# A change to a kernel

A Trainium2 kernel in raw Bass. Each change is traced through the code before it is run; then its result is given, and at the end why.

## The inputs

From the reference program:

~~~python
D_MODEL = 2048
BATCH = 1
SEQ = 256
DEPTH = 2
DEC_BATCH = 8
DEC_SEQ = 4
PAST_LEN = 1024
PAGE_SIZE = 128
D_A = D_MODEL // 2
A_GROUPS = 8
A_CHUNK = 128
B_HEADS = 8
B_HEAD_DIM = (D_MODEL // 2) // B_HEADS
D_B = B_HEADS * B_HEAD_DIM
MOBA_BLOCK = 256
MOBA_TOPK = 3
Q_BLOCK = 128
D_C = D_MODEL
CONV_W = 31
N_AB = (DEPTH + 1) // 2
N_CONV = DEPTH // 2
EPS = 1e-6
NEG = -1e30
kernel_name = 'hybrid_chunkmlp_moba_conformer_decode_step'
_drawn_inputs = setup_inputs
def setup_inputs(seed: int = 0) -> dict:
    key = jax.random.key(seed)
    ks = jax.random.split(key, 32)
    f = jnp.float32
    n_pages = PAST_LEN // PAGE_SIZE
    n_phys = (DEC_BATCH * n_pages * 5) // 4
    nrm = lambda k, s, sc: jax.random.normal(k, s, f) * sc
    d_ab_in = 3 * D_A + 4 * D_B
    perm = jax.random.permutation(ks[5], n_phys)[:DEC_BATCH * n_pages]
    return {
        'x_prompt': nrm(ks[0], (BATCH, SEQ, D_MODEL), 1.0),
        'x_sample': nrm(ks[1], (DEC_BATCH, DEC_SEQ, D_MODEL), 1.0),
        'cache_b_k': nrm(ks[2], (N_AB, n_phys, PAGE_SIZE, B_HEADS, B_HEAD_DIM), 1.0),
        'cache_b_v': nrm(ks[3], (N_AB, n_phys, PAGE_SIZE, B_HEADS, B_HEAD_DIM), 1.0),
        'state_c_conv': nrm(ks[4], (N_CONV, DEC_BATCH, CONV_W - 1, D_C), 0.5),
        'page_table': perm.reshape(DEC_BATCH, n_pages).astype(jnp.int32),
        'c_prompt': nrm(ks[6], (BATCH, D_MODEL), 1.0),
        'c_sample': nrm(ks[7], (DEC_BATCH, D_MODEL), 1.0),
        'ada_w': nrm(ks[8], (DEPTH, D_MODEL, 3 * D_MODEL), 0.5 * D_MODEL ** -0.5),
        'ada_b': nrm(ks[9], (DEPTH, 3 * D_MODEL), 0.01),
        'norm_g': 1.0 + nrm(ks[10], (DEPTH, D_MODEL), 0.05),
        'ab_w_in': nrm(ks[11], (N_AB, D_MODEL, d_ab_in), D_MODEL ** -0.5),
        'a_ln_g': 1.0 + nrm(ks[12], (N_AB, D_A), 0.05),
        'a_ln_b': nrm(ks[13], (N_AB, D_A), 0.05),
        'a_ws': nrm(ks[14], (N_AB, A_GROUPS, A_CHUNK, A_CHUNK), A_CHUNK ** -0.5),
        'a_bs': 1.0 + nrm(ks[15], (N_AB, A_GROUPS, A_CHUNK), 0.1),
        'ab_w_out': nrm(ks[16], (N_AB, D_A + D_B, D_MODEL), (D_A + D_B) ** -0.5),
        'c_w_in': nrm(ks[17], (N_CONV, D_MODEL, 3 * D_C), D_MODEL ** -0.5),
        'c_conv_w': nrm(ks[18], (N_CONV, CONV_W, D_C), CONV_W ** -0.5),
        'c_conv_b': nrm(ks[19], (N_CONV, D_C), 0.01),
        'c_ln_g': 1.0 + nrm(ks[20], (N_CONV, D_C), 0.05),
        'c_ln_b': nrm(ks[21], (N_CONV, D_C), 0.05),
        'c_w_out': nrm(ks[22], (N_CONV, D_C, D_MODEL), D_C ** -0.5),
        'final_norm_g': 1.0 + nrm(ks[23], (D_MODEL,), 0.05),
    }
def setup_inputs(seed=0):
    import zlib
    import numpy as np
    out = dict(_drawn_inputs(seed))
    spreads = {}
    factors = {'ada_b': 3.653, 'a_bs': 5.728, 'c_conv_b': 8.0, 'c_ln_g': 8.0, 'c_ln_b': 8.0}
    for name, (base, spread) in spreads.items():
        noise = np.random.default_rng([zlib.crc32(name.encode()), seed]).standard_normal(out[name].shape)
        drawn = base * np.exp(spread * noise) if base else spread * noise
        out[name] = __import__('jax').numpy.asarray(drawn.astype(out[name].dtype))
    for name, factor in factors.items():
        out[name] = (out[name] * factor).astype(out[name].dtype)
    return out
~~~

## The kernel

This version passes the check below. Parts that the changes do not touch are left out, as marked.

~~~python
from contextlib import ExitStack
import concourse.bass as bass
from concourse import mybir
F32 = mybir.dt.float32
F32R = mybir.dt.float32r
I32 = mybir.dt.int32
ACT = mybir.ActivationFunctionType
ALU = mybir.AluOpType
AX = mybir.AxisListType
P = 128
D = 2048
KC = D // P
SEQ = 256
NS, DS = 8, 4
SR0 = SEQ
R = SEQ + NS * DS
HEADS, HD = 8, 128
DA = 1024
GC = DA // P
# ... lines 20 to 23 left out
CW = 31
HALO = CW - 1
NC9 = 1 + NS
EPS = 1e-6
# ... lines 28 to 30 left out
PAIRS_QKV, PAIRS_REST, PAIRS_OUT, PAIRS_AB, PAIRS_Z = 12, 16, 8, 16, 8
# ... lines 32 to 44 left out
EXPOS = HALO + DS
def trunk(nc, x_prompt, x_sample, cache_k, cache_v, state_conv, page_table, c_prompt, c_sample, ada_w, ada_b,
# ... lines 47 to 56 left out
    xp_v = x_prompt[0]
    xs_v = x_sample.rearrange("s i d -> (s i) d")
# ... lines 59 to 65 left out
    with ExitStack() as ctx:
        def sb(name, shape, dt=F32):
            return ctx.enter_context(nc.sbuf_tensor(name, shape, dt))
        def sem(name):
            return ctx.enter_context(nc.semaphore(name))
        XT = sb("XT", [P, KC, R])
# ... lines 72 to 74 left out
        ACTS = sb("ACTS", [P, NACT])
        WRAW = sb("WRAW", [P, 4, 4, 256])
        WHI = sb("WHI", [P, 4, 4, 256], F32R)
        WLO = sb("WLO", [P, 4, 4, 256], F32R)
        XR = sb("XR", [P, 4, 2048])
        CT = sb("CT", [P, KC, 32])
        ADA = sb("ADA", [P, 48, NC9])
        VT = sb("VT", [P, 208])
        IDENT = sb("IDENT", [P, P])
        ONES = sb("ONES", [P, P])
        SCR = sb("SCR", [P, 3 * R])
        CWT = sb("CWT", [P, KC, CW])
        RT = sb("RT", [P, 4])
        PS = ctx.enter_context(nc.psum_tensor("PS", [P, 8, 512], F32))
        ACC = [0, 1, 2, 3]
        M0, M1, M2, M3 = 4, 5, 6, 7
        RB = SCR[:, 0:R]
        SQ = [SCR[:, R:2 * R], SCR[:, 2 * R:3 * R]]
        ADAS = SCR[:, R:R + 512]
        PTAB = SCR[0:1, R + 512:R + 576].bitcast(I32)
        RZ = SCR[:, 0:2]
        V_NORM = VT[:, 0:32]
# ... lines 97 to 100 left out
        def A(lo, n, parts=P):
            return ACTS[0:parts, lo:lo + n]
        def chunks(first, n):
            return A(first * R, n * R).rearrange("p (c r) -> p c r", r=R)
        Q, K, V = chunks(0, 8), chunks(8, 8), chunks(16, 8)
        ZB, U, VA, ZA = chunks(24, 8), chunks(32, 8), chunks(40, 8), chunks(48, 8)
# ... lines 107 to 113 stand in the diff
        KROW = [A(o, DA), A(o + 1024, DA), A(o + 2048, DA, 32)]
        VROW = [A(o + 3072, DA), A(o + 4096, DA)]
        PMASK = A(o + 5120, 384)
        PP = [A(o + 5504, 384), A(o + 5888, 384)]
        PPT = [A(o + 6272, 384), A(o + 6656, 384)]
        PST = A(o + 7040, 16)
        KT = [A(o, 4096).rearrange("p (b j h n) -> p b j h n", b=2, j=4, h=2),
              WRAW[:].rearrange("p c k n -> p (c k n)").rearrange("p (b j h n) -> p b j h n", b=2, j=4, h=2)]
        QM = A(o + 4096, 2048).rearrange("p (s h c) -> p s h c", s=NS, h=HEADS)
        SROW = A(o + 6144, 1152)
        BIAS = A(o + 7296, 1024)
        KSM = A(o + 8320, 512)
# ... lines 126 to 138 left out
        OROW = A(16 * R + 1024, DA)
        PTS = A(16 * R + 2048, 256).rearrange("p (t c) -> p t c", t=2)
        WST = A(8 * R, 1024).rearrange("p (g t) -> p g t", g=GC)
        WSROW = A(8 * R + 1024, 1024).rearrange("p (g t) -> p g t", g=GC)
        W4 = A(8 * R + 2048, 128)
        VAROW = A(16 * R, 2048).rearrange("p (c n) -> p c n", c=2)
        BSB = A(24 * R, 1024).rearrange("p (g t) -> p g t", g=GC)
        AVROW = A(24 * R + 1024, DA, 32)
        GP = SEQ + HALO + NS * EXPOS
        GLU = A(0, KC * GP).rearrange("p (c n) -> p c n", n=GP)
        Y = HF
        STROW = [A(HOFF, D, 120), A(HOFF + D, D, 120)]
# ... lines 151 to 157 stand in the diff
        s_ident = sem("identity_built")
        s_setup_pe = sem("setup_transposed")
        s_setup_cp = sem("setup_copied")
# ... lines 161 to 164 left out
            "ws_landed", "w4_landed", "yb_ready", "av_rows", "av_stored", "va_centred", "ya_ready", "va_mean",
            "va_normalised", "varow_by_act", "varow_by_dve", "mix_added"))
        cl_rdy, ln_mean, ln_y, ln_r, ln_s, ln_z, f_cpa, f_cpd, s_fin = (sem(n) for n in (
# ... lines 168 to 174 stand in the diff
        ada_cp, ada_tr, ada_done = sem("ada_copied"), sem("ada_turned"), sem("ada_done")
        s_sq, s_sqmm = sem("squares_ready"), sem("squares_summed")
        s_hf, s_hh, s_hl = sem("rows_normalised"), sem("input_hi"), sem("input_lo")
        s_act, s_dve, s_pool = sem("act_chain"), sem("dve_chain"), sem("pool_chain")
        s_stat, s_root = sem("statistic_ready"), sem("root_ready")
# ... lines 180 to 198 left out
        cp_tr, cp_cp = sem("conv_rows_turned"), sem("conv_rows_copied")
        f_tr, f_row = sem("final_turned"), sem("final_scaled")
        n1_sq, n1_add, n1_sum, n1_mod = sem("x1_squares"), sem("x1_squares_added"), sem("x1_squares_summed"), sem("x1_modulated")
# ... lines 202 to 207 stand in the diff
        OUTS = [0]
        chain_n = {"act": 0, "dve": 0, "pool": 0}
        chain_sem = {"act": s_act, "dve": s_dve, "pool": s_pool}
        def link(eng, who, ins):
            chain_n[who] += 1
            ins.then_inc(chain_sem[who], 1)
            eng.wait_ge(chain_sem[who], chain_n[who])
        def bc(ap, shape):
            return ap.to_broadcast(shape)
        def part(ap):
            return ap.rearrange("p c (s i) -> p c s i", i=DS)
        def store(eng, dst, src):
            eng.dma_start(dst, src).then_inc(s_out, 16)
            OUTS[0] += 1
# ... lines 222 to 228 stand in the diff
                load_w(sp, p, c, w_v, col, first, turn)
        def split_hi(act, p, c, first=False):
            act.wait_ge(w_raw[c], 16 * p + 16)
            if not first:
                act.wait_ge(w_used, 4 * (p - 1) + c + 1)
# ... lines 234 to 240 stand in the diff
        def split_lo4(eng, p):
            for c in range(4):
                split_lo(eng, p, c)
        def products(pe, p, parity, inputs, first=False, turn=0):
# ... lines 245 to 251 stand in the diff
                    for n in range(2):
                        out = PS[:, ACC[2 * parity + n], 0:R]
                        whi, wlo = WHI[:, c, kk, n * P:(n + 1) * P], WLO[:, c, kk, n * P:(n + 1) * P]
# ... lines 255 to 258 left out
                last.then_inc(w_used, 1)
        def copy_out(dve, p, parity, n):
            dve.wait_ge(w_used, 4 * p + 4)
            dst = A(n * R, 2 * R) if isinstance(n, int) else ACTS[:, bass.ds(n * R, 2 * R)]
            dve.tensor_copy(dst.rearrange("p (c r) -> p c r", r=R),
                            PS[:, 2 * parity:2 * parity + 2, 0:R]).then_inc(acc_free, 1)
        def add_gated(dve, p, parity, n, seq):
            dve.wait_ge(w_used, 4 * p + 4)
# ... lines 267 to 278 left out
            dve.tensor_tensor(xs, acc, xs, ALU.add).then_inc(s_res, 1)
            dve.wait_ge(s_res, (0 if seq is None else seq) + 1)
            dve.sem_inc(acc_free, 1)
        def load_ada(sp, quad, layer, col, first=False, only=None):
# ... lines 283 to 289 left out
        def ada_sum_block(pe, quad, a, first=False):
            if not first:
                pe.wait_ge(ada_cp, a)
            for c in range(4):
                pe.wait_ge(x_rdy[c], 32 * quad + 32)
                for kk in range(4):
                    last = pe.matmul(PS[32 * kk:32 * kk + 32, M0, :], CT[:, 4 * c + kk, :],
                                     XR[:, c, kk * 512:(kk + 1) * 512], start=c == 0, stop=c == 3)
                last.then_inc(x_used, 1)
        def ada_copy(act, quad, a, first=False):
            act.wait_ge(x_used, 4 * quad + 4)
            if not first:
                act.wait_ge(ada_tr, a)
            act.activation(ADAS, PS[:, M0, :], ACT.Copy).then_inc(ada_cp, 1)
        def ada_turn(pe, a, first=False):
            pe.wait_ge(ada_cp, a + 1)
            if not first:
                pe.wait_ge(ada_done, a)
            for m in range(4):
                last = pe.transpose(PS[:, M1, m * P:(m + 1) * P], ADAS[:, m * P:(m + 1) * P], IDENT[:])
            last.then_inc(ada_tr, 1)
        def ada_reduce(dve, a, b, layer):
            dve.wait_ge(ada_tr, a + 1)
            dst = ADA[:, bass.ds(4 * b, 4), :]
            src = PS[:, M1, :].rearrange("p (m j r) -> p m r j", m=4, j=4)[:, :, 0:NC9, :]
            dve.tensor_reduce(dst, src, AX.X, ALU.add).then_inc(ada_part, 1)
            dve.wait_ge(ada_part, a + 1)
            bias = V_ADAB[:, bass.ds(48 * layer + 4 * b, 4)]
            dve.tensor_tensor(dst, dst, bc(bias.unsqueeze(2), [P, 4, NC9]), ALU.add).then_inc(ada_done, 1)
        def scale_times_gain(dve, layer):
            sc = ADA[:, 16:32, :]
            link(dve, "dve", dve.tensor_scalar(sc, sc, 1.0, None, ALU.add))
            link(dve, "dve", dve.tensor_tensor(sc, sc, bc(V_NORM[:, 16 * layer:16 * layer + 16].unsqueeze(2), [P, 16, NC9]), ALU.mult))
        def squares(act, src, n, base):
            for k in range(n):
                if base + k >= 2:
                    act.wait_ge(s_sqmm, base + k - 1)
                act.activation(SQ[k % 2], src[:, k, :], ACT.Square).then_inc(s_sq, 1)
        def sum_squares(pe, n, base, bank):
            for k in range(n):
                pe.wait_ge(s_sq, base + k + 1)
                pe.matmul(PS[:, bank, 0:R], ONES[:], SQ[k % 2], start=k == 0, stop=k == n - 1).then_inc(s_sqmm, 1)
        def variance_inverse(dve, base, bank, width, stat):
            dve.wait_ge(s_sqmm, base)
            link(dve, "dve", dve.tensor_scalar(RB, PS[:, bank, 0:R], 1.0 / width, EPS, ALU.mult, ALU.add))
            dve.reciprocal(RB, RB).then_inc(s_stat, 1)
        def root(act, n):
            act.wait_ge(s_stat, n)
            act.activation(RB, RB, ACT.Sqrt).then_inc(s_root, 1)
        def normalise(dve, n, base):
            dve.wait_ge(s_root, n)
            xs, hs = part(XT[:, :, SR0:R]), part(HF[:, :, SR0:R])
# ... lines 342 to 345 left out
            for k in range(KC + 2):
                if k < KC:
                    dve.tensor_tensor(HF[:, k, 0:SEQ], XT[:, k, 0:SEQ], RB[:, 0:SEQ], ALU.mult).then_inc(s_hf, 1)
                if k >= 2:
                    lo_part(dve, HF, k - 2, k - 2, base + k - 2)
        def lo_part(dve, src, k, dst, count):
            dve.wait_ge(s_hh, count + 1)
            dve.tensor_tensor(HL[:, dst, :], src[:, k, :], HH[:, dst, :].bitcast(F32), ALU.subtract).then_inc(s_hl, 1)
        def modulate(act, hf_base, used):
            if used:
                act.wait_ge(w_used, used)
            for k in range(KC):
                act.wait_ge(s_hf, hf_base + k + 1)
                link(act, "act", act.activation(HF[:, k, 0:SEQ], HF[:, k, 0:SEQ], ACT.Identity,
# ... lines 360 to 371 stand in the diff
                            (a_ln_b.rearrange("l (k p) -> (l k) p", p=P), 8),
                            (c_conv_b.rearrange("l (k p) -> (l k) p", p=P), 16),
                            (c_ln_g.rearrange("l (k p) -> (l k) p", p=P), 16),
                            (c_ln_b.rearrange("l (k p) -> (l k) p", p=P), 16),
                            (final_norm_g.rearrange("(k p) -> k p", p=P), 16)):
# ... lines 377 to 451 stand in the diff
                link(dve, "dve", dve.tensor_scalar(OTMP[:, b, :], IOTA4, QROW, None, ALU.is_le))
            link(dve, "dve", dve.tensor_tensor(OTMP, OTMP, OMASK, ALU.mult))
            link(dve, "dve", dve.tensor_scalar(OTMP, OTMP, -NEG, NEG, ALU.mult, ALU.add))
# ... lines 455 to 486 stand in the diff
            if i >= 4:
                act.wait_ge(w_used, i - 3)
            act.activation(WHI[:, i % 4], WRAW[:, i % 4], ACT.Copy).then_inc(w_hi, 1)
# ... lines 490 to 496 stand in the diff
            link(pool, "pool", pool.memset(IDENT[:], 0.0))
            pool.affine_select(out=IDENT[:], in_=IDENT[:], compare_op=ALU.not_equal, fill=1.0, base=0,
                               pattern=[[-1, P]], channel_multiplier=1).then_inc(s_ident, 1)
            pool.memset(ONES[:], 1.0).then_inc(s_ident, 1)
            pool.memset(RT[:], 1.0).then_inc(s_ident, 1)
# ... lines 502 to 518 left out
            pool.wait_ge(s_hl, KC)
            pool.iota(PMASK[:, 0:P], [[1, P]], base=0, channel_multiplier=-1, allow_small_or_imprecise_dtypes=True)
            link(pool, "pool", pool.iota(PMASK[:, P:384], [[1, 2 * P]], base=-P, channel_multiplier=-1,
                                         allow_small_or_imprecise_dtypes=True))
            pool.affine_select(out=PMASK[:, 0:P], in_=PMASK[:, 0:P], compare_op=ALU.is_ge, fill=-1e33, base=0,
# ... lines 524 to 543 stand in the diff
                    last = pe.matmul(out, wlo, HH[:, k, :], start=False, stop=kk == 3)
            last.then_inc(w_used, 1)
        def part_out(dve, i):
# ... lines 547 to 553 stand in the diff
            else:
                if j < 2:
                    dve.wait_ge(acc_part, PAIRS_QKV * kg)
                dve.tensor_tensor(dst, src, dst, ALU.add).then_inc(done, 1)
        def qkv_pe(pe):
# ... lines 559 to 581 stand in the diff
            for i in range(NQKV):
                kg, j = i // PAIRS_QKV, i % PAIRS_QKV
# ... lines 584 to 597 stand in the diff
                     + [(V, rt, half) for rt in range(2) for half in range(2)])
        def rows_pe(pe):
            pe.wait_ge(acc_free, 12)
            for f, (t, rt, half) in enumerate(ROW_FILLS):
                if f >= 4:
                    pe.wait_ge((s_rowc, s_rowc2)[f % 2], (f - 4) // 2 + 1)
                rows = P if rt < 2 else NS * DS
                for x in range(4):
                    last = pe.transpose(PS[0:rows, ACC[f % 4], x * P:(x + 1) * P],
                                        t[:, 4 * half + x, rt * P:rt * P + rows], IDENT[:])
# ... lines 608 to 612 left out
        def row_copy(eng, f):
            t, rt, half = ROW_FILLS[f]
            rows = P if rt < 2 else NS * DS
            dst = (KROW if f < 6 else VROW)[rt][:, half * 512:(half + 1) * 512]
            eng.wait_ge(s_rowt, f + 1)
# ... lines 618 to 623 left out
        def rows_dve(dve):
# ... lines 625 to 628 left out
            dve.tensor_copy(VNEW[0:NS * DS, :].rearrange("p (a n) -> p a n", a=2), PS[0:NS * DS, M2:M3 + 1, :]).then_inc(s_vz, 1)
        def rows_pool(pool):
            for sem_c, sem_d, dst, src in ((2, 1, kp_v[0:P], KROW[0]), (2, 2, kp_v[P:2 * P], KROW[1]),
# ... lines 632 to 634 left out
                pool.dma_start(dst, src).then_inc(s_kv, 16)
            pool.wait_ge(s_vz, 1)
            pool.dma_start(vs_v, VNEW[0:NS * DS, :]).then_inc(s_kv, 16)
# ... lines 638 to 673 left out
        def prompt_act(act):
            for h in range(HEADS + 1):
                if h < HEADS:
# ... lines 677 to 679 left out
                    act.activation(pp[:, P:384], pp[:, P:384], ACT.Exp, bias=st[:, 1:2], accum_out=st[:, 3:4]).then_inc(s_pe1, 1)
                g = h - 1
                if g >= 0:
# ... lines 683 to 685 left out
                    act.activation(PPT[g % 2], PS[:, ACC[2 + g % 2], 0:384], ACT.Copy).then_inc(s_pc, 1)
                if h in (2, 4, 6, 8):
                    ada_copy(act, 9 + h // 2, 9 + h // 2)
        def prompt_dve(dve):
            dve.wait_ge(s_pm, 1)
            for h in range(HEADS + 2):
                if h < HEADS:
# ... lines 693 to 696 left out
                    dve.scalar_tensor_tensor(pp, PMASK, SLOPES[h], PS[:, ACC[h % 2], 0:384], ALU.mult, ALU.add).then_inc(s_pb, 1)
# ... lines 698 to 708 left out
                if 0 <= g < HEADS:
                    dve.wait_ge(s_po, g + 1)
                    dve.tensor_copy(Q[:, g, 0:SEQ], PS[:, (M2, M3)[g % 2], 0:SEQ]).then_inc(s_pf, 1)
# ... lines 712 to 787 left out
        def kphase_dve(dve):
# ... lines 789 to 804 left out
            for b in range(2):
                with dve.Fori(0, 4) as tp:
                    q = 4 * b + tp
                    for j in range(4):
                        for hh in (1, 3):
                            dst = kt_wait(dve, q, j, hh)
                            dve.tensor_copy(dst, PS[:, ACC[hh], :]).then_inc(kt_d, 1)
                    dve.wait_ge(ks_head, 4 * q + 8)
                    dve.tensor_reduce(GATE[:, bass.ds(tp, 1)], PS[:, M0, 0:BLOCK], AX.X, ALU.add)
                    dve.tensor_tensor(SROW[:, bass.ds(BLOCK * tp, BLOCK)], PS[:, M0, 0:BLOCK],
                                      BIAS[:, bass.ds(BLOCK * tp, BLOCK)], ALU.add).then_inc(ks_free, 1)
# ... lines 816 to 893 left out
        def o_place(dve, b):
            dve.wait_ge(o_tr, b + 1)
            for h in range(HEADS):
                src = PS[:, M2 + h // 4, (h % 4) * P:(h % 4 + 1) * P].rearrange("p (j g q) -> p j g q", j=4, g=HEADS)[:, :, h, :]
# ... lines 898 to 931 left out
        def gmlp_pool(pool):
            pool.wait_ge(o_row, 2)
            pool.dma_start(WSROW, a_ws[0].rearrange("g t s -> t g s")).then_inc(g_wld, 16)
            for g in range(GC):
                pool.dma_start(W4[:, 16 * g:16 * g + 16].rearrange("p (t s) -> p t s", s=DS),
                               a_ws[0, g, 0:DS, 0:DS].unsqueeze(0).to_broadcast([P, DS, DS])).then_inc(g_w4, 16)
            pool.wait_ge(g_wld, 16)
            pool.affine_select(out=WSROW, in_=WSROW, compare_op=ALU.is_ge, fill=0.0, base=0,
                               pattern=[[0, GC], [-1, P]], channel_multiplier=1).then_inc(g_ws, 1)
            pool.wait_ge(g_yb, 1)
            pool.dma_start(BSB, a_bs.rearrange("o g t -> o (g t)").to_broadcast([P, GC * P])).then_inc(g_bs, 16)
            pool.wait_ge(g_av, 2)
            pool.dma_start(av_v, AVROW).then_inc(g_avst, 16)
        def gmlp_act(act):
            split_hi4(act, P_OUT0)
            act.wait_ge(acc_free, P_OUT0)
            act.activation(VA, VA, ACT.Gelu_apprx_tanh).then_inc(g_act, 1)
            act.activation(U, U, ACT.Gelu_apprx_tanh).then_inc(g_act, 1)
# ... lines 950 to 956 stand in the diff
            for k in range(GC):
                act.activation(HH[:, GC + k, :], Q[:, k, :], ACT.Copy).then_inc(s_hh, 1)
            for x in range(2):
                act.wait_ge(g_vt, 2 * x + 1)
                act.activation(VAROW[:, x, 0:512], PS[:, ACC[2 * x], :], ACT.Copy).then_inc(g_vca, 1)
            act.wait_ge(g_vt, 5)
            act.activation(AVROW[:, 0:512], PS[0:NS * DS, M2, :], ACT.Copy).then_inc(g_av, 1)
            for k in range(GC):
                act.wait_ge(g_ya, 1)
                act.activation(HH[:, k, :], VA[:, k, :], ACT.Copy).then_inc(s_hh, 1)
        def gmlp_pe(pe):
            pe.wait_ge(g_act, 1)
# ... lines 969 to 975 stand in the diff
                last = pe.transpose(PS[:, M2 + g // 4, (g % 4) * P:(g % 4 + 1) * P], WSROW[:, g, :], IDENT[:])
            last.then_inc(g_wst, 1)
            pe.wait_ge(g_vn, GC)
            for c in range(2):
                for half in range(2):
                    for x in range(4):
                        last = pe.transpose(PS[:, ACC[2 * c + half], x * P:(x + 1) * P],
                                            VA[:, 4 * half + x, c * P:(c + 1) * P], IDENT[:])
                    last.then_inc(g_vt, 1)
            pe.wait_ge(g_wsc, 1)
            for g in range(GC):
# ... lines 987 to 990 left out
            for g in range(GC):
                if g >= 4:
                    pe.wait_ge(g_mr, g - 3)
                for c in range(2):
                    last = pe.matmul(PS[:, ACC[g % 4], c * P:(c + 1) * P], VAROW[:, c, g * P:(g + 1) * P],
                                     WST[:, g, :], start=True, stop=True)
                last.then_inc(g_mix, 1)
        def gmlp_dve(dve):
            dve.wait_ge(g_mean, 1)
            link(dve, "dve", dve.tensor_scalar(RB, PS[:, M0, 0:R], 1.0 / DA, None, ALU.mult))
            dve.tensor_tensor(VA, VA, bc(RB.unsqueeze(1), [P, GC, R]), ALU.subtract).then_inc(g_ln, 1)
# ... lines 1002 to 1008 stand in the diff
            link(dve, "dve", dve.tensor_tensor(VA, VA, bc(RB.unsqueeze(1), [P, GC, R]), ALU.mult))
            for k in range(GC):
                dve.tensor_scalar(VA[:, k, :], VA[:, k, :], V_ALNG[:, k:k + 1], V_ALNB[:, k:k + 1], ALU.mult, ALU.add).then_inc(g_vn, 1)
            dve.wait_ge(g_wst, 1)
            dve.tensor_copy(WST, PS[:, M2:M3 + 1, :].rearrange("p a (g t) -> p (a g) t", t=P)).then_inc(g_wsc, 1)
            for x in range(2):
                dve.wait_ge(g_vt, 2 * x + 2)
                dve.tensor_copy(VAROW[:, x, 512:1024], PS[:, ACC[2 * x + 1], :]).then_inc(g_vcd, 1)
            dve.wait_ge(g_vt, 5)
            dve.tensor_copy(AVROW[:, 512:1024], PS[0:NS * DS, M3, :]).then_inc(g_av, 1)
            dve.wait_ge(g_w4, 16 * GC)
            dve.wait_ge(g_bs, 16)
            dve.wait_ge(g_vn, GC)
# ... lines 1022 to 1037 left out
            dve.wait_ge(g_mr, GC)
            dve.wait_ge(g_act, 4)
            link(dve, "dve", dve.tensor_tensor(VA, VA, U, ALU.mult))
            dve.tensor_tensor(VA, VA, ZA, ALU.mult).then_inc(g_ya, 1)
            for k in range(GC):
                lo_part(dve, VA, k, k, KC + GC + k)
        def out0_pe(pe):
            pe.wait_ge(g_mr, GC)
# ... lines 1046 to 1055 left out
        def pair_square(act, x):
# ... lines 1057 to 1059 left out
            act.activation(SQ2[x % 3], XT[:, 2 * x:2 * x + 2, :], ACT.Square).then_inc(n1_sq, 1)
        def pair_add(dve, x):
# ... lines 1062 to 1064 left out
            else:
                dve.wait_ge(n1_add, x)
                dve.tensor_tensor(S2, S2, SQ2[x % 3], ALU.add).then_inc(n1_add, 1)
# ... lines 1068 to 1088 left out
        def state_pool(pool):
            pool.wait_ge(s_hl, 2 * KC)
# ... lines 1091 to 1121 left out
        def norm1_act(act):
# ... lines 1123 to 1127 left out
            act.wait_ge(w_used, 4 * P_AB)
            for k in range(KC):
                if k % 2 == 0:
                    act.wait_ge(s_hf, 4 + k // 4 + 1)
# ... lines 1132 to 1135 left out
                act.activation(HH[:, k, :], HF[:, k, :], ACT.Copy).then_inc(s_hh, 1)
        def norm1_dve(dve):
# ... lines 1138 to 1140 left out
            dve.reciprocal(RB, RB).then_inc(s_stat, 1)
            dve.wait_ge(st_tr, 8)
            dve.wait_ge(s_root, 3)
            for q in range(5):
                if q < 4:
                    ks = slice(4 * q, 4 * q + 4)
                    hs = part(HF[:, ks, SR0:R])
# ... lines 1148 to 1175 left out
        def spread(act, m, piece):
# ... lines 1177 to 1184 left out
            src = bass.AP(tensor=gp.tensor, offset=gp.offset, ap=[gp.ap[0], [1, hi - lo], [4, 64]])
# ... lines 1186 to 1188 left out
        def taps(dve, m, w0, w1):
            n0 = TAPN * m
            for w in range(w0, w1):
                src = EX[:, w:w + DS, :].rearrange("p o l -> p (o l)")
# ... lines 1193 to 1329 left out
        def z_dve(dve):
# ... lines 1331 to 1335 left out
            for q in range(4):
                y = Y[:, 4 * q:4 * q + 4, :]
                dve.tensor_tensor(y, y, bc(RB.unsqueeze(1), [P, 4, R]), ALU.subtract).then_inc(ln_y, 1)
            dve.wait_ge(ln_sum, 1)
            link(dve, "dve", dve.tensor_scalar(RB, PS[:, M1, 0:R], 1.0 / D, EPS, ALU.mult, ALU.add))
            dve.reciprocal(RB, RB).then_inc(s_stat, 1)
            dve.wait_ge(s_root, 4)
            for q in range(4):
                y = Y[:, 4 * q:4 * q + 4, :]
                dve.tensor_tensor(y, y, bc(RB.unsqueeze(1), [P, 4, R]), ALU.mult).then_inc(ln_r, 1)
# ... lines 1346 to 1356 left out
        def cln_pool(pool):
            pool.wait_ge(acc_free, P_Z)
            pool.tensor_copy(CL[:, :, 0:HALO], GLU[:, :, SEQ:SEQ + HALO])
            src = GLU[:, :, SEQ + HALO:GP].rearrange("p c (s o) -> p c s o", o=EXPOS)[:, :, :, HALO:EXPOS]
            pool.tensor_copy(CL[:, :, HALO:62].rearrange("p c (s i) -> p c s i", i=DS), src).then_inc(cl_rdy, 1)
# ... lines 1362 to 1364 left out
        def final_turn(pe, f):
            g, rt = f // 3, f % 3
            rows = P if rt < 2 else NS * DS
# ... lines 1368 to 1374 left out
        def out1_pe(pe):
# ... lines 1376 to 1384 left out
            for rt in range(3):
                rows = P if rt < 2 else NS * DS
# ... lines 1387 to 1390 left out
        def last_square(act, x):
# ... lines 1392 to 1394 left out
            act.activation(PS[:, M2:M3 + 1, 0:R], XT[:, 2 * x:2 * x + 2, :], ACT.Square).then_inc(n2_sq, 1)
            for k in (2 * x, 2 * x + 1):
                act.activation(YF[:, k, :], XT[:, k, :], ACT.Identity, scale=V_FIN[:, k:k + 1]).then_inc(f_row, 1)
        def last_add(dve, x):
            dve.wait_ge(n2_sq, x + 1)
            if x == 0:
                dve.tensor_copy(SF, PS[:, M2:M3 + 1, 0:R]).then_inc(n2_add, 1)
            else:
                dve.wait_ge(n2_add, x)
                dve.tensor_tensor(SF, PS[:, M2:M3 + 1, 0:R], SF, ALU.add).then_inc(n2_add, 1)
        def row_view(f):
            g, rt = f // 3, f % 3
            rows = P if rt < 2 else NS * DS
            return YROW[rt][:, 512 * g:512 * g + 512], PS[0:rows, FB[f], :], rows, rt
        def out1_act(act):
# ... lines 1410 to 1421 left out
            act.wait_ge(s_stat, 5)
            act.activation(RT[:, 0:3], RT[:, 0:3], ACT.Sqrt).then_inc(s_root, 1)
            act.wait_ge(s_root, 5)
# ... lines 1425 to 1427 left out
            dst, src, rows, rt = row_view(10)
            act.activation(dst, src, ACT.Identity, scale=RT[0:rows, rt:rt + 1]).then_inc(f_end1, 1)
        def row_copy_out(act, f):
            act.wait_ge(f_tr, f + 1)
            dst, src, rows, rt = row_view(f)
            act.activation(dst, src, ACT.Copy).then_inc(f_cpa, 1)
        def row_copy_dve(dve, f):
            dve.wait_ge(f_tr, f + 1)
            dst, src, rows, rt = row_view(f)
            dve.tensor_copy(dst, src).then_inc(f_cpd, 1)
        def out1_dve(dve):
# ... lines 1439 to 1451 left out
            dve.reciprocal(RT[:, 0:3], RT[:, 0:3]).then_inc(s_stat, 1)
            dve.wait_ge(s_root, 5)
# ... lines 1454 to 1456 left out
            for rt in (0, 2):
                rows = P if rt < 2 else NS * DS
                dve.tensor_scalar(YROW[rt][:, 0:1536], YROW[rt][:, 0:1536], RT[0:rows, rt:rt + 1], None, ALU.mult)
                dst, src, rows, rt = row_view(9 + rt)
                dve.tensor_scalar(dst, src, RT[0:rows, rt:rt + 1], None, ALU.mult).then_inc(f_end0, 1)
        def out1_pool(pool):
# ... lines 1463 to 1466 left out
            for s in range(NS):
                store(pool, conv_sample[0, s, HALO - DS:HALO, :], CPROW[HALO + DS * s:HALO + DS * s + DS])
        def rest_col(n):
            return 256 * (24 + n if n < 4 else n - 4)
# ... lines 1471 to 1478 stand in the diff
                    q = 2 * kg + 2 + x
                    for c in range(4):
                        load_ada(sp, q, 0 if q < 8 else 1, ada_col(q), only=c)
                        part_load(sp, 12 * kg + 4 + 4 * x + c)
                if kg < 3:
                    for i in range(12 * kg + 12, 12 * kg + 16):
                        part_load(sp, i)
            for q in range(10, 14):
                load_ada(sp, q, 1, ada_col(q))
            sp.wait_ge(s_ptab, 16)
# ... lines 1489 to 1607 left out
~~~

## The check

Each version is built for the chip and then run in the instruction-level simulator with its race detector on. The run must end, and the outputs must be finite and agree with the reference within bounds. A version can fail by a data race, a semaphore race, a deadlock, NaN or inf, wrong values, a read of memory that it has not written, or a refusal by the build. The simulator fills memory that was never written with NaN and refuses most reads of bytes that still belong to an earlier tile.

## Change 1, to the kernel above

~~~diff
--- before.py
+++ after.py
@@ -107,7 +107,8 @@
         XROW = [A(0, D), A(2048, D), A(4096, D, 32)]
         CROW = A(6144, D, 32)
         VROWS1, VROWS2 = A(8192, P, 112), A(8320, P, 96)
-        CWROW = A(8448, D, CW)
+        CWROW = A(16 * R, D, CW)
+        DIAG = A(15744, R)
         HOFF = KC * (SEQ + HALO + NS * EXPOS)
         HF = A(HOFF, KC * R).rearrange("p (c r) -> p c r", r=R)
         o = 24 * R
@@ -151,7 +152,7 @@
         EX = A(HOFF + KC * R, EXPOS * TAPROWS).rearrange("p (o l) -> p o l", l=TAPROWS)
         Z = XR[:].rearrange("p a n -> p (a n)")[:, 0:KC * R].rearrange("p (c r) -> p c r", r=R)
         YROW = [A(HOFF, D), A(HOFF + D, D), A(HOFF + 2 * D, D, 32)]
-        s_rows = sem("rows_loaded")
+        s_rows = [sem(f"rows_loaded{t}") for t in range(3)]
         s_cz = sem("crow_zeroed")
         s_vec = sem("vectors_loaded")
         s_ptab = sem("page_table_loaded")
@@ -168,7 +169,8 @@
             "conv_tail_saved", "cln_mean", "cln_centred", "cln_scaled", "cln_silu", "cln_gated", "final_by_act",
             "final_by_dve", "y_stored"))
         w_raw = [sem(f"w_raw{c}") for c in range(4)]
-        w_hi, w_lo, w_used = sem("w_hi"), sem("w_lo"), sem("w_used")
+        w_lo = [sem(f"w_lo{c}") for c in range(4)]
+        w_hi, w_used = sem("w_hi"), sem("w_used")
         acc_free = sem("acc_free")
         x_rdy = [sem(f"x_rdy{c}") for c in range(4)]
         x_used = sem("x_used")
@@ -202,6 +204,9 @@
         n2_sq, n2_add, n2_sum = sem("x2_squares"), sem("x2_squares_added"), sem("x2_squares_summed")
         f_end0, f_end1 = sem("y_by_dve"), sem("y_by_act")
         xt_tr, xt_cp, acc_part = sem("x_turned"), sem("x_copied"), sem("partial_sums_taken")
+        x_sq, x_diag, x_rb, s_sc = sem("x_row_squares"), sem("x_factors_spread"), sem("x_factors_summed"), sem("scale_ready")
+        s_cw, s_cwt = sem("conv_weights_loaded"), sem("conv_weights_turned")
+        s_xn = sem("x_times_factor")
         s_out = sem("outputs_stored")
         s_zero = sem("halo_zeroed")
         block = ctx.enter_context(nc.Block())
@@ -222,7 +227,7 @@
         def load_w(sp, p, c, w_v, col, first=False, turn=0):
             k = 4 * ((c + turn) % 4)
             if not first:
-                sp.wait_ge(w_lo, 4 * (p - 1) + c + 1)
+                sp.wait_ge(w_lo[c], p)
             sp.dma_start(WRAW[:, c], w_v[:, k:k + 4, bass.ds(col, 256)]).then_inc(w_raw[c], 16)
         def load_pair(sp, p, w_v, col, first=False, turn=0):
             for c in range(4):
@@ -234,7 +239,7 @@
             act.activation(WHI[:, c], WRAW[:, c], ACT.Copy).then_inc(w_hi, 1)
         def split_lo(eng, p, c):
             eng.wait_ge(w_hi, 4 * p + c + 1)
-            eng.tensor_tensor(WLO[:, c], WRAW[:, c], WHI[:, c].bitcast(F32), ALU.subtract).then_inc(w_lo, 1)
+            eng.tensor_tensor(WLO[:, c], WRAW[:, c], WHI[:, c].bitcast(F32), ALU.subtract).then_inc(w_lo[c], 1)
         def split_hi4(act, p, first=False):
             for c in range(4):
                 split_hi(act, p, c, first)
@@ -245,7 +250,7 @@
             if not first:
                 pe.wait_ge(acc_free, p - 1)
             for c in range(4):
-                pe.wait_ge(w_lo, 4 * p + c + 1)
+                pe.wait_ge(w_lo[c], p + 1)
                 pe.wait_ge(s_hl, inputs + 4 * c + 4)
                 for kk in range(4):
                     k = 4 * ((c + turn) % 4) + kk
@@ -360,12 +365,12 @@
                                                 bias=ADA[:, k, 0:1], scale=ADA[:, 16 + k, 0:1]))
                 act.activation(HH[:, k, :], HF[:, k, :], ACT.Copy).then_inc(s_hh, 1)
         def start_act(act):
+            act.dma_start(XROW[0], xp_v[0:P]).then_inc(s_rows[0], 16)
+            act.dma_start(XROW[1], xp_v[P:2 * P]).then_inc(s_rows[1], 16)
+            act.dma_start(XROW[2], xs_v).then_inc(s_rows[2], 16)
             act.wait_ge(s_cz, 1)
             act.dma_start(CROW[0:1, :], c_prompt).then_inc(s_crow, 16)
             act.dma_start(CROW[1:NC9, :], c_sample).then_inc(s_crow, 16)
-            act.dma_start(XROW[0], xp_v[0:P]).then_inc(s_rows, 16)
-            act.dma_start(XROW[1], xp_v[P:2 * P]).then_inc(s_rows, 16)
-            act.dma_start(XROW[2], xs_v).then_inc(s_rows, 16)
             at = 0
             for t, rows in ((norm_g.rearrange("l (k p) -> (l k) p", p=P), 32),
                             (a_ln_g.rearrange("l (k p) -> (l k) p", p=P), 8),
@@ -377,75 +382,95 @@
                 act.dma_start(VROWS1[at:at + rows, :], t).then_inc(s_vec, 16)
                 at += rows
             act.dma_start(VROWS2, ada_b.rearrange("l (k p) -> (l k) p", p=P)).then_inc(s_vec, 16)
-            act.dma_start(CWROW, c_conv_w[0]).then_inc(s_vec, 16)
+            act.dma_start(PTAB, page_table.rearrange("(a s) t -> a (s t)", a=1)).then_inc(s_ptab, 16)
             act.wait_ge(s_crow, 32)
             act.activation(CROW, CROW, ACT.Silu).then_inc(s_silu, 1)
-            act.dma_start(PTAB, page_table.rearrange("(a s) t -> a (s t)", a=1)).then_inc(s_ptab, 16)
+            act.wait_ge(s_ident, 3)
+            for t, rows in ((0, P), (1, P), (2, NS * DS)):
+                act.wait_ge(s_rows[t], 16)
+                act.activation(XSQ[t], XROW[t], ACT.Square, accum_out=RT[0:rows, t:t + 1]).then_inc(x_sq, 1)
+            act.wait_ge(s_stat, 1)
+            act.activation(RT[:, 0:3], RT[:, 0:3], ACT.Sqrt).then_inc(s_root, 1)
             ada_copy(act, 0, 0, first=True)
-            for k in range(KC):
-                act.wait_ge(xt_cp, k + 1)
-                if k >= 2:
-                    act.wait_ge(s_sqmm, k - 1)
-                act.activation(SQ0[k % 2], XT[:, k, :], ACT.Square).then_inc(s_sq, 1)
+            part_hi(act, 0)
+            act.wait_ge(xt_tr, KC)
+            act.wait_ge(s_setup_pe, 2)
+            act.dma_start(CWROW, c_conv_w[0]).then_inc(s_cw, 16)
             ada_copy(act, 1, 1)
-            for i in range(4):
+            modulate4(act, 0)
+            for i in range(1, 4):
                 part_hi(act, i)
-            root(act, 1)
-            modulate4(act, 0)
-        SQ0 = [A(13536 + R * x, R) for x in range(2)]
+        XSQ = [A(HOFF, D), A(HOFF + D, D), A(HOFF, D, NS * DS)]
         NQKV = 4 * PAIRS_QKV
         def ada_col(a):
             return 512 * ((a // 2) + 4 * (a % 2)) if a < 8 else 512 * (a - 8)
         def ada_home(dve, a):
             ada_reduce(dve, a, (a // 2) + 4 * (a % 2) if a < 8 else a - 8, 0 if a < 8 else 1)
+        def x_turn(pe, k):
+            if k >= 4:
+                pe.wait_ge(xt_cp, k - 3)
+            for t, rows in ((0, P), (1, P), (2, NS * DS)):
+                last = pe.transpose(PS[:, ACC[k % 4], t * P:t * P + rows], XROW[t][:, k * P:(k + 1) * P],
+                                    IDENT[0:rows, 0:rows])
+            last.then_inc(xt_tr, 1)
         def start_pe(pe):
             pe.wait_ge(s_ident, 3)
+            for t in range(3):
+                pe.wait_ge(s_rows[t], 16)
+            for k in range(8):
+                x_turn(pe, k)
             pe.wait_ge(s_silu, 1)
             for k in range(KC):
                 last = pe.transpose(PS[:, M3, k * 32:(k + 1) * 32], CROW[:, k * P:(k + 1) * P], IDENT[0:32, 0:32])
             last.then_inc(s_setup_pe, 1)
+            pe.wait_ge(s_vec, 8 * 16)
+            pe.transpose(PS[:, M2, 0:112], VROWS1, IDENT[0:112, 0:112])
+            pe.transpose(PS[:, M2, 112:208], VROWS2, IDENT[0:96, 0:96]).then_inc(s_setup_pe, 1)
             pe.wait_ge(s_setup_cp, 1)
             ada_sum_block(pe, 0, 0, first=True)
-            pe.wait_ge(s_vec, 9 * 16)
-            pe.transpose(PS[:, M2, 0:112], VROWS1, IDENT[0:112, 0:112])
-            pe.transpose(PS[:, M2, 112:208], VROWS2, IDENT[0:96, 0:96]).then_inc(s_setup_pe, 1)
+            for k in range(8, KC):
+                x_turn(pe, k)
             ada_turn(pe, 0, first=True)
-            pe.wait_ge(s_rows, 48)
-            for k in range(KC):
-                if k >= 4:
-                    pe.wait_ge(xt_cp, k - 3)
-                for t, rows in ((0, P), (1, P), (2, NS * DS)):
-                    last = pe.transpose(PS[:, ACC[k % 4], t * P:t * P + rows], XROW[t][:, k * P:(k + 1) * P],
-                                        IDENT[0:rows, 0:rows])
-                last.then_inc(xt_tr, 1)
-                if k == 7:
-                    for x in range(KC):
-                        last = pe.transpose(PS[:, M3, x * CW:(x + 1) * CW], CWROW[:, x * P:(x + 1) * P], IDENT[0:CW, 0:CW])
-                    last.then_inc(s_setup_pe, 1)
             pe.wait_ge(s_consts, 1)
             pe.wait_ge(s_setup_cp, 2)
             pe.transpose(PS[:, M2, 0:P], ROWSEED, IDENT[:]).then_inc(s_setup_pe, 1)
-            pe.wait_ge(s_setup_cp, 3)
-            for k in range(KC):
-                pe.wait_ge(s_sq, k + 1)
-                pe.matmul(PS[:, M3, 0:R], ONES[:], SQ0[k % 2], start=k == 0, stop=k == KC - 1).then_inc(s_sqmm, 1)
+            pe.wait_ge(x_diag, 1)
+            for t, rows in ((0, P), (1, P), (2, NS * DS)):
+                last = pe.matmul(PS[:, M3, t * P:t * P + rows], ONES[0:rows, :], DIAG[0:rows, t * P:t * P + rows],
+                                 start=True, stop=True)
+            last.then_inc(x_rb, 1)
             ada_sum_block(pe, 1, 1)
             ada_turn(pe, 1)
+        def x_copy(dve, k):
+            dve.wait_ge(xt_tr, k + 1)
+            dve.tensor_copy(XT[:, k, :], PS[:, ACC[k % 4], 0:R]).then_inc(xt_cp, 1)
         def start_dve(dve):
+            for k in range(8):
+                x_copy(dve, k)
             dve.wait_ge(s_setup_pe, 1)
             dve.tensor_copy(CT[:], PS[:, M3, :].rearrange("p (k c) -> p k c", c=32)).then_inc(s_setup_cp, 1)
             dve.wait_ge(s_setup_pe, 2)
             dve.tensor_copy(VT[:], PS[:, M2, 0:208]).then_inc(s_setup_cp, 1)
+            dve.wait_ge(x_sq, 3)
+            link(dve, "dve", dve.tensor_scalar(RT[:, 0:3], RT[:, 0:3], 1.0 / D, EPS, ALU.mult, ALU.add))
+            dve.reciprocal(RT[:, 0:3], RT[:, 0:3]).then_inc(s_stat, 1)
+            for k in range(8, KC):
+                x_copy(dve, k)
+            dve.wait_ge(s_root, 1)
+            for t, rows in ((0, P), (1, P), (2, NS * DS)):
+                last = dve.tensor_scalar(DIAG[0:rows, t * P:t * P + rows], IDENT[0:rows, 0:rows], RT[0:rows, t:t + 1], None,
+                                         ALU.mult)
+            last.then_inc(x_diag, 1)
             ada_home(dve, 0)
-            for k in range(KC):
-                dve.wait_ge(xt_tr, k + 1)
-                dve.tensor_copy(XT[:, k, :], PS[:, ACC[k % 4], 0:R]).then_inc(xt_cp, 1)
-                if k == 8:
-                    dve.wait_ge(s_setup_pe, 3)
-                    dve.tensor_copy(CWT[:], PS[:, M3, 0:KC * CW].rearrange("p (k c) -> p k c", c=CW)).then_inc(s_setup_cp, 1)
-            dve.wait_ge(s_setup_pe, 4)
+            dve.wait_ge(s_setup_pe, 3)
             dve.tensor_copy(QROW, PS[:, M2, 0:1])
             link(dve, "dve", dve.tensor_copy(SLROW, PS[:, M2, 32:33]))
+            dve.wait_ge(x_rb, 1)
+            link(dve, "dve", dve.tensor_copy(RB, PS[:, M3, 0:R]))
+            dve.wait_ge(xt_cp, KC)
+            for kg in range(4):
+                ks = slice(4 * kg, 4 * kg + 4)
+                dve.tensor_tensor(HF[:, ks, :], XT[:, ks, :], bc(RB.unsqueeze(1), [P, 4, R]), ALU.mult).then_inc(s_xn, 1)
             dve.wait_ge(s_consts, 2)
             dve.tensor_scalar(BIAS, BIAS, SLROW, None, ALU.mult)
             for b in range(2):
@@ -455,32 +480,31 @@
             for b in range(2):
                 last = dve.scalar_tensor_tensor(OMASK[:, b, :], IOTA4, SLROW, OTMP[:, b, :], ALU.mult, ALU.add)
             last.then_inc(s_setup_cp, 1)
-            variance_inverse(dve, KC, M3, D, 1)
-            for i in range(4):
-                split_lo(dve, 0, i)
+            split_lo(dve, 0, 0)
             ada_home(dve, 1)
-            dve.wait_ge(s_root, 1)
-            normalise4(dve, 0)
+            scale4(dve, 0)
             for k in range(4):
                 lo_part(dve, HF, k, k, k)
-        def normalise4(dve, kg):
+            for i in range(1, 4):
+                split_lo(dve, 0, i)
+        def scale4(dve, kg):
             ks = slice(4 * kg, 4 * kg + 4)
             sc = ADA[:, 16 + 4 * kg:20 + 4 * kg, :]
             dve.wait_ge(ada_done, 2 * kg + 2)
             link(dve, "dve", dve.tensor_scalar(sc, sc, 1.0, None, ALU.add))
-            link(dve, "dve", dve.tensor_tensor(sc, sc, bc(V_NORM[:, ks].unsqueeze(2), [P, 4, NC9]), ALU.mult))
+            dve.tensor_tensor(sc, sc, bc(V_NORM[:, ks].unsqueeze(2), [P, 4, NC9]), ALU.mult).then_inc(s_sc, 1)
+            dve.wait_ge(s_sc, kg + 1)
+            dve.wait_ge(s_xn, kg + 1)
             hs = part(HF[:, ks, SR0:R])
-            link(dve, "dve", dve.tensor_tensor(HF[:, ks, SR0:R], XT[:, ks, SR0:R],
-                                               bc(RB[:, SR0:R].unsqueeze(1), [P, 4, NS * DS]), ALU.mult))
             link(dve, "dve", dve.tensor_tensor(hs, hs, bc(sc[:, :, 1:NC9].unsqueeze(3), [P, 4, NS, DS]), ALU.mult))
-            link(dve, "dve", dve.tensor_tensor(hs, hs, bc(ADA[:, ks, 1:NC9].unsqueeze(3), [P, 4, NS, DS]), ALU.add))
-            dve.tensor_tensor(HF[:, ks, 0:SEQ], XT[:, ks, 0:SEQ], bc(RB[:, 0:SEQ].unsqueeze(1), [P, 4, SEQ]),
-                              ALU.mult).then_inc(s_hf, 1)
+            dve.tensor_tensor(hs, hs, bc(ADA[:, ks, 1:NC9].unsqueeze(3), [P, 4, NS, DS]), ALU.add).then_inc(s_hf, 1)
         def modulate4(act, kg):
+            act.wait_ge(s_sc, kg + 1)
+            act.wait_ge(s_xn, kg + 1)
             for k in range(4 * kg, 4 * kg + 4):
-                act.wait_ge(s_hf, kg + 1)
                 link(act, "act", act.activation(HF[:, k, 0:SEQ], HF[:, k, 0:SEQ], ACT.Identity,
                                                 bias=ADA[:, k, 0:1], scale=ADA[:, 16 + k, 0:1]))
+                act.wait_ge(s_hf, kg + 1)
                 act.activation(HH[:, k, :], HF[:, k, :], ACT.Copy).then_inc(s_hh, 1)
         def part_hi(act, i):
             act.wait_ge(w_raw[i % 4], 16 * (i // 4) + 16)
@@ -490,7 +514,7 @@
         def part_load(sp, i):
             kg, j = i // PAIRS_QKV, i % PAIRS_QKV
             if i >= 4:
-                sp.wait_ge(w_lo, i - 3)
+                sp.wait_ge(w_lo[i % 4], i // 4)
             sp.dma_start(WRAW[:, i % 4], win_v[:, 4 * kg:4 * kg + 4, bass.ds(256 * (12 + j), 256)]).then_inc(w_raw[i % 4], 16)
         def start_pool(pool):
             pool.memset(CROW, 0.0).then_inc(s_cz, 1)
@@ -524,20 +548,24 @@
                                pattern=[[-1, P]], channel_multiplier=1)
             pool.affine_select(out=PMASK[:, P:384], in_=PMASK[:, P:384], compare_op=ALU.is_ge, fill=-1e33, base=P,
                                pattern=[[-1, 2 * P]], channel_multiplier=1).then_inc(s_pm, 1)
+        PART_SETS = [ACC[0:2], ACC[2:4], [M2, M3]]
+        ADA_AT = [(3, 8), (2, 8), (2, 8), (2, 8)]
+        def part_set(i):
+            return PART_SETS[i % 3 if i < NQKV - PAIRS_QKV else i % 2]
         def part_products(pe, i):
             kg, j = i // PAIRS_QKV, i % PAIRS_QKV
-            if 2 <= i < NQKV - PAIRS_QKV + 2:
-                pe.wait_ge(acc_part, i - 1)
-            elif i >= 2:
+            if 3 <= i < NQKV - PAIRS_QKV + 2:
+                pe.wait_ge(acc_part, i - 2)
+            elif i >= 3:
                 pe.wait_ge(acc_free, j - 1)
-            pe.wait_ge(w_lo, i + 1)
-            if j == 0:
-                pe.wait_ge(s_hl, 4 * kg + 4)
-            c = i % 4
+            pe.wait_ge(w_lo[i % 4], i // 4 + 1)
+            c, banks = i % 4, part_set(i)
             for kk in range(4):
                 k = 4 * kg + kk
+                if j == 0:
+                    pe.wait_ge(s_hl, k + 1)
                 for n in range(2):
-                    out = PS[:, ACC[2 * (i % 2) + n], 0:R]
+                    out = PS[:, banks[n], 0:R]
                     whi, wlo = WHI[:, c, kk, n * P:(n + 1) * P], WLO[:, c, kk, n * P:(n + 1) * P]
                     pe.matmul(out, whi, HH[:, k, :], start=kk == 0, stop=False)
                     pe.matmul(out, whi, HL[:, k, :], start=False, stop=False)
@@ -547,7 +575,7 @@
             kg, j = i // PAIRS_QKV, i % PAIRS_QKV
             dve.wait_ge(w_used, i + 1)
             dst = A(2 * j * R, 2 * R).rearrange("p (c r) -> p c r", r=R)
-            src = PS[:, 2 * (i % 2):2 * (i % 2) + 2, 0:R]
+            src = PS[:, part_set(i)[0]:part_set(i)[0] + 2, 0:R]
             done = acc_free if kg == 3 else acc_part
             if kg == 0:
                 dve.tensor_copy(dst, src).then_inc(done, 1)
@@ -559,23 +587,26 @@
             for i in range(NQKV):
                 kg, j = i // PAIRS_QKV, i % PAIRS_QKV
                 part_products(pe, i)
-                if j == 2:
-                    ada_sum_block(pe, 2 * kg + 2, 2 * kg + 2)
-                if j == 3:
-                    ada_turn(pe, 2 * kg + 2)
-                if j == 8:
-                    ada_sum_block(pe, 2 * kg + 3, 2 * kg + 3)
-                if j == 9:
-                    ada_turn(pe, 2 * kg + 3)
+                for x in range(2):
+                    if j == ADA_AT[kg][x]:
+                        ada_sum_block(pe, 2 * kg + 2 + x, 2 * kg + 2 + x)
+                    if j == ADA_AT[kg][x] + 1:
+                        ada_turn(pe, 2 * kg + 2 + x)
+                if i == 4:
+                    pe.wait_ge(s_cw, 16)
+                    pe.wait_ge(acc_part, 3)
+                    for k in range(KC):
+                        last = pe.transpose(PS[:, M3, k * CW:(k + 1) * CW], CWROW[:, k * P:(k + 1) * P], IDENT[0:CW, 0:CW])
+                    last.then_inc(s_cwt, 1)
+                    pe.wait_ge(s_setup_cp, 4)
         def qkv_act(act):
             for i in range(NQKV):
                 kg, j = i // PAIRS_QKV, i % PAIRS_QKV
                 if i + 4 < NQKV:
                     part_hi(act, i + 4)
-                if j == 2:
-                    ada_copy(act, 2 * kg + 2, 2 * kg + 2)
-                if j == 8:
-                    ada_copy(act, 2 * kg + 3, 2 * kg + 3)
+                for x in range(2):
+                    if j == ADA_AT[kg][x]:
+                        ada_copy(act, 2 * kg + 2 + x, 2 * kg + 2 + x)
                 if j == 9 and kg < 3:
                     modulate4(act, kg + 1)
         def qkv_dve(dve):
@@ -584,14 +615,18 @@
                 part_out(dve, i)
                 if i + 4 < NQKV:
                     split_lo(dve, (i + 4) // 4, i % 4)
-                if j == 3:
+                if i == 3:
+                    dve.wait_ge(s_cwt, 1)
+                    dve.tensor_copy(CWT[:], PS[:, M3, 0:KC * CW].rearrange("p (k c) -> p k c", c=CW)).then_inc(s_setup_cp, 1)
+                if j == ADA_AT[kg][0] + 1:
                     ada_home(dve, 2 * kg + 2)
-                if j == 9:
+                if j == ADA_AT[kg][1] + 1:
                     ada_home(dve, 2 * kg + 3)
                     if kg < 3:
-                        normalise4(dve, kg + 1)
-                        for k in range(4 * kg + 4, 4 * kg + 8):
-                            lo_part(dve, HF, k, k, k)
+                        scale4(dve, kg + 1)
+                if kg < 3 and j >= 10:
+                    for k in (4 * kg + 2 * j - 16, 4 * kg + 2 * j - 15):
+                        lo_part(dve, HF, k, k, k)
             dve.wait_ge(acc_free, 12)
             dve.tensor_scalar(Q, Q, QSCALE, None, ALU.mult).then_inc(s_qs, 1)
         ROW_FILLS = ([(K, rt, half) for rt in range(3) for half in range(2)]
@@ -950,7 +985,7 @@
             act.activation(ZB, ZB, ACT.Silu).then_inc(g_act, 1)
             act.activation(ZA, ZA, ACT.Silu).then_inc(g_act, 1)
             act.wait_ge(g_ln, 1)
-            squares(act, VA, GC, KC)
+            squares(act, VA, GC, 0)
             root(act, 2)
             act.wait_ge(g_yb, 1)
             act.wait_ge(w_used, 4 * P_OUT0)
@@ -969,7 +1004,7 @@
             for k in range(GC):
                 last = pe.matmul(PS[:, M0, 0:R], ONES[:], VA[:, k, :], start=k == 0, stop=k == GC - 1)
             last.then_inc(g_mean, 1)
-            sum_squares(pe, GC, KC, M1)
+            sum_squares(pe, GC, 0, M1)
             pe.wait_ge(g_ws, 1)
             pe.wait_ge(o_cp, 2)
             for g in range(GC):
@@ -1002,7 +1037,7 @@
             dve.wait_ge(g_act, 3)
             dve.wait_ge(o_cp, 2)
             dve.tensor_tensor(Q, Q, ZB, ALU.mult).then_inc(g_yb, 1)
-            variance_inverse(dve, KC + GC, M1, DA, 2)
+            variance_inverse(dve, GC, M1, DA, 2)
             for k in range(GC):
                 lo_part(dve, Q, k, GC + k, KC + k)
             dve.wait_ge(s_root, 2)
@@ -1471,8 +1506,9 @@
         @block.sync
         def _(sp):
             load_ada(sp, 0, 0, ada_col(0), first=True)
+            part_load(sp, 0)
             load_ada(sp, 1, 0, ada_col(1))
-            for i in range(4):
+            for i in range(1, 4):
                 part_load(sp, i)
             for kg in range(4):
                 for x in range(2):
~~~

### Trace

1. Hunks in order.
- Layout: `CWROW` moves to 16R, `DIAG` is added at 15744.
- `s_rows` becomes three semaphores and `w_lo` four.
- New: `x_sq, x_diag, x_rb, s_sc, s_cw, s_cwt, s_xn`.
- `load_w`, `split_lo` and `products` use `w_lo[c]`.
- `start_act`: row DMAs first, row squares into `XSQ` with sums in `RT`, late `CWROW` DMA.
- `start_pe`/`start_dve`: new order, diagonal matmul into M3, `HF` = x times factor early.
- `normalise4` becomes `scale4`; `modulate4` waits on `s_sc`, `s_xn`, `s_hf`.
- `part_load` waits per slot; parts rotate through three bank sets including M2/M3; `ADA_AT`; conv weights turned at i=4; `lo_part` spread over j=10, 11.
- gMLP square bases drop from KC to 0. The sync queue loads part 0 earlier.

2. Addresses. R=288 and HOFF=16*558=8928. `XROW` covers 0..6144, `CROW` 6144..8192, the vector rows 8192..8448. `CWROW` is 4608..6656 on 31 partitions, over `XROW[2]` and `CROW`. Is its DMA early? ACT waits `xt_tr` KC and `s_setup_pe` 2, so all x and `CROW` transposes are complete. ACT's own square of `XROW[2]` is complete through `x_sq` 3, then `s_stat` 1. The silu precedes `s_setup_pe` 1. Both old tenants are finished.

3. Who overwrites `CWROW`? `part_out(j)` writes 576j..576j+576; j=7 ends at 4608 and j=8 starts there. It waits `w_used` 9, which PE raises after the i=4 transposes, and matmuls complete in program order. The read is before the overwrite.

4. `XSQ`: 8928..10976, 10976..13024, and again 8928 on 32 partitions. The third square overwrites the first's dump without a completion wait between them. Nobody reads the dump, and the PSUM page calls the ScalarE queue strict FIFO, so the final content is immaterial. Whether the detector reports a same-engine write after write is not settled by the Trainium skill; this stays as a small risk. The later `HF` write on DVE waits `x_sq` 3, so it is ordered.

5. `RT`: the memset is the third `s_ident` increment and ACT waits for 3. The sums land in columns 0, 1 and 2 (32 rows); column 2 rows 32+ hold 1.0, so scale, reciprocal and root stay finite. DVE waits `x_sq` 3, links, raises `s_stat` 1; ACT roots and raises `s_root` 1; DVE waits it before `DIAG`. The final norm's seeding of `RT` is left out, but the leftover values are finite.

6. Diagonal matmul: K=rows, M=128, N=128, 128, 32 into M3 columns 0..287. Each group starts and stops at once, so a cleared bit harms no open sum. Ones times diag(r) gives r in every partition, as `RB` needs. M3's previous reader, the `CT` copy, is covered by `s_setup_cp` 1. `DIAG` starts where `KSM` ends; the printed `ZA` and `EX` overlap it too, and any other tenants are in lines left out.

7. Start order, for a cycle. PE turns 0..7 need `xt_cp` up to 4, and DVE copies eight without other waits. `CROW` and vectors follow: seven DMAs in the loop plus `VROWS2` make eight, matching `8 * 16`. PE turn 12 needs `xt_cp` 9, after DVE's `x_sq` 3, which ACT reaches without PE. `ada_turn(0)` needs `ada_cp` 1, after `s_stat` 1. DVE's `s_root` 1 comes before `DIAG`, then PE's `x_diag`. ACT's second copy waits `x_used` 8, raised by PE after `x_rb`. DVE splits slot 0 after `w_hi` 1, does `ada_home(1)`, scales, waits `s_hh`, then splits 1..3; ACT issues `part_hi` 0, modulate, `part_hi` 1..3 in the same order. No circle forms.

8. `scale4`/`modulate4`. Could ACT and DVE collide in `HF`? ACT's Identity touches 0:SEQ, DVE touches SR0:R; the combined Copy waits `s_hf` kg+1. The scale is final at `s_sc`, and the shift block kg comes with `ada_done` 2kg+2. `RB` is linked before the multiply, `xt_cp` KC covers `XT`, and `s_xn` covers the read of `HF`. `VT`'s first reader on DVE sits behind links and `ada_part`.

9. Per-slot `w_lo`. Part i needs i//4+1: i=0 gives 1, i=22 gives 6, i=47 gives 12. Reload waits i//4, meaning the previous split of that slot. Pair p=12 then waits `w_lo[c]` 12 for loading and 13 for products. The counts agree.

10. Bank sets. i=2 takes M2/M3 without an accumulator wait; `w_lo[2]` 1 comes from DVE after its copies of `QROW`, `SLROW` and `RB`, which read those banks. i=3 waits `acc_part` 1 and reuses set 0. i=20 waits 18, releasing part 17's set 2. i=35 waits 33, releasing part 32. i=36 uses set 0, last used by 33, and waits 34. i=37 uses set 1, last used by 34, and waits 35. i=38 waits `acc_free` 1 and i=39 waits 2. Every reuse is ordered.

11. Conv weights: after part 4 (set 1), PE waits `s_cw` 16 and `acc_part` 3, so part 2's M3 is read. 16*31=496 columns fit the bank. DVE at i=3 waits `s_cwt`; PE reached it needing `acc_part` 3 and slot 0's second split, both done by DVE at i≤2. `ada_turn(2)` before it needs `ada_cp` 3, from ACT at i=3 after `part_hi(7)`, which needs `w_used` 4. The `CWT` copy is the fourth `s_setup_cp` (CT, VT, OMASK, CWT); PE waits 4 before part 5 rewrites M3.

12. `ADA_AT`: quad 2 moves to j=3. SP interleaves its pieces, which wait for PE's use of quad 1, with parts 4..7, which need only first splits. Quad 3's first piece waits for PE's i=3 use while parts 4..7 are behind already issued loads. In kg=1, part 18 needs `w_lo[2]` 4, the split of 14, made at DVE i=10. PE at 14 is supplied.

13. `lo_part` at j=10 handles 4kg+4, 5 and at j=11 handles 6, 7. DVE i=10 needs `w_hi` 15, which ACT issues after modulating; that needs `s_sc` and `s_hf` from DVE i=9. PE part 12 waits `s_hl` 5..8 one chunk at a time. It runs through.

14. gMLP bases: the start no longer raises `s_sq` or `s_sqmm`, so base 0 and the final wait GC=8 fit. `s_root` 2 and `s_stat` 2 still follow one start increment. `s_hf` still totals four. Uses of renumbered semaphores in omitted lines cannot be judged.

15. Weighing: no printed line yields a cycle, stale read or miscount. The riskiest new access is the `CWROW` DMA over `XROW[2]` and `CROW`, closed by `act.wait_ge(xt_tr, KC)` and `act.wait_ge(s_setup_pe, 2)`. The residual risk is a race report over the `XSQ` overlap or an unseen tenant of `DIAG`. The forecast is a pass.

Verdict before the run: it passes the check (chance of passing: 77 in 100).

### Result

The version failed with a data race.

~~~text
RaceCondition: Single-core race (core 0)
WRITE(ACTS) without proper synchronization with prior op WRITE(ACTS) which is Activation instruction #16, but this WRITE is only synchronized with Activation instructions through #0.
Prior Instruction I-10235 : ACT Activation wait:S[rows_loaded0]>=16 out=[dt.float32@ACTS_set+8928:[[16128, 128], [1, 2048]], dt.float32@RT_set:[[4, 128], [1, 1]]] in=[dt.float32@ACTS_set:[[16128, 128], [1, 2048]], 0, 1, 0] func=ActivationFunctionType.Square  update:S[x_row_squares]++1
Current Instruction I-10239 : ACT Activation wait:S[rows_loaded2]>=16 out=[dt.float32@ACTS_set+8928:[[16128, 32], [1, 2048]], dt.float32@RT_set+2:[[4, 32], [1, 1]]] in=[dt.float32@ACTS_set+4096:[[16128, 32], [1, 2048]], 0, 1, 0] func=ActivationFunctionType.Square  update:S[x_row_squares]++1
~~~

## Trying a fix

Step 4 found it: I-10235 dumps `XSQ[0]` at `ACTS_set+8928`, and I-10239 dumps `XSQ[2]` there, synchronized only through Activation #0. A completion wait is owed before the third square; moving it up to `HOFF + 2 * D` would run into `BIAS` at 14208.

~~~diff
--- before.py
+++ after.py
@@ -389,4 +389,6 @@
             for t, rows in ((0, P), (1, P), (2, NS * DS)):
                 act.wait_ge(s_rows[t], 16)
+                if t == 2:
+                    act.wait_ge(x_sq, 2)
                 act.activation(XSQ[t], XROW[t], ACT.Square, accum_out=RT[0:rows, t:t + 1]).then_inc(x_sq, 1)
             act.wait_ge(s_stat, 1)
~~~

At `t == 2` both earlier squares have raised `x_sq`, so both dumps are complete before the third write. The third increment comes after the wait, and DVE still waits for 3, so no count changes. The two squares need no later event, so no cycle arises. The remaining risk is a fault hidden behind this early one: a left-out tenant of `DIAG` or `XSQ`, or the reordered `s_setup_cp` counts. Printed lines show none, which favours a pass. Chance of passing: 80 in 100.

The patched version passed the check.

The run confirms that a completion wait before the third square clears the reported race and that no second fault shows; the patched version was not run on a chip. The count of 2 also waits for the second square, whose dump at 10976 to 13024 shares no bytes with the third. Both squares raise the one counter `x_sq`, in the order of ScalarE's strict FIFO queue, so a count of 1 would already say that the first had finished. The change otherwise stays. In the printed code no output value depends on the added order, because nothing reads the dumps.

## Why change 1 failed

The message gives the rule for ScalarE: a second write by it to bytes that its earlier instruction wrote must be ordered after that instruction's completion, and queue order does not count. Before the change, `SQ0[k % 2]` was reused only behind `act.wait_ge(s_sqmm, k - 1)`.

On a chip the printed code shows no harm: nothing reads the scratch, the sums go to separate columns of `RT`, and DVE's `HF` writes come after `dve.wait_ge(x_sq, 3)`. A chip was not run.

The trace in hindsight. Step 4 reached the exact pair and then let it go: "Nobody reads the dump, ... so the final content is immaterial". That argues about values, whereas the check reports the unordered overlap whatever the values. Strict FIFO was taken as nearly enough, although neighbouring functions such as `modulate4` and `scale4` put `link` or a semaphore wait between dependent instructions of one engine. Step 15 then ranked this certain overlap as residual risk.

Its other worry, an unseen tenant of `DIAG`, did not materialise: the patched version keeps `DIAG` where it was and passes. Steps 5 and 7, on the counts of `x_sq` and the start order, hold, and they are what makes an added wait on `x_sq` safe from a cycle.

To carry over. When a change gives several instructions of one engine other than TensorE scratch outputs, compare the address ranges pairwise, partitions included, and for each overlap look for a wait, direct or through another engine, or an explicit drain, that puts the later write after the earlier one's completion, even if nobody reads the bytes: this checker reports the write after write.
